# A change to a kernel

A Trainium2 kernel in raw Bass. Each change is traced through the code before it is run; then its result is given, and at the end why.

## The inputs

From the reference program:

~~~python
D_MODEL = 1024
BATCH = 1
SEQ = 256
DEPTH = 2
HEAD_DIM = 64
MLA_HEADS = D_MODEL // 2 // HEAD_DIM
MLA_NOPE = 64
MLA_ROPE = 32
MLA_QK = MLA_NOPE + MLA_ROPE
MLA_V = HEAD_DIM
Q_LORA = 3 * D_MODEL // 8
KV_LORA = D_MODEL // 4
ROPE_THETA = 10000.0
Q_BLOCK = 128
DIL_HEADS = D_MODEL // 2 // HEAD_DIM
DIL_HD = HEAD_DIM
DIL_PATTERNS = ((128, 1), (512, 4), (2048, 16))
DIL_Q_BLOCK = 64
N_BUCKETS = 32
MAX_DIST = 1024
MIX_WIDTH = MLA_HEADS * MLA_V + DIL_HEADS * DIL_HD
IN_SPLITS = (Q_LORA, KV_LORA, MLA_ROPE, DIL_HEADS * DIL_HD, DIL_HEADS * DIL_HD, DIL_HEADS * DIL_HD)
IN_WIDTH = sum(IN_SPLITS)
D_FF = 2816
CONV_W = 3
EPS = 1e-6
GRID_W = 64
CTX_LEN = 256
ATTN_W = D_MODEL // 2
N_Q_HEADS = ATTN_W // HEAD_DIM
N_KV_HEADS = max(1, N_Q_HEADS // 4)
GQA_GROUP = N_Q_HEADS // N_KV_HEADS
KV_W = N_KV_HEADS * HEAD_DIM
ROPE_AXIS_DIM = HEAD_DIM // 2
FOURIER_W = D_MODEL // 4
FOURIER_GROUPS = 4
FOURIER_GROUP_DIM = FOURIER_W // FOURIER_GROUPS
HYENA_BANDS = 16
def setup_inputs(seed=0):
    out = dict(first_inputs(seed))
    for name, value in second_inputs(seed + 1).items():
        if name != "x":
            out[name + "_2"] = value
    return out
def setup_inputs(seed=0):
    import zlib
    import numpy as np
    out = dict(_drawn_inputs(seed))
    spreads = {}
    factors = {'attn_norm': 7.655,
     'g_cq': 8.0,
     'g_ckv': 8.0,
     'g_mla_q': 8.0,
     'g_mla_k': 8.0,
     'g_dil_q': 8.0,
     'g_dil_k': 8.0,
     'conv_b': 5.238,
     'g_pre_mix_2': 3.54,
     'g_post_mix_2': 16.594,
     'g_post_ffn_2': 20.339,
     'g_q_2': 8.0,
     'g_k_2': 8.0,
     'b_hy_conv_2': 30.431,
     'hy_b1_2': 6.263,
     'hy_fr1_2': 8.0,
     'hy_b2_2': 4.174,
     'hy_fr2_2': 8.0,
     'b_ffn_conv_2': 7.129,
     'g_pre_ffn_2': 3.62}
    for name, (base, spread) in spreads.items():
        noise = np.random.default_rng([zlib.crc32(name.encode()), seed]).standard_normal(out[name].shape)
        drawn = base * np.exp(spread * noise) if base else spread * noise
        out[name] = jnp.asarray(drawn.astype(out[name].dtype))
    for name, factor in factors.items():
        out[name] = (out[name] * factor).astype(out[name].dtype)
    return out
~~~

## The kernel

This version passes the check below. Parts that the changes do not touch are left out, as marked.

~~~python
from contextlib import ExitStack
import numpy as np
import concourse.bass as bass
from concourse import mybir
F32 = mybir.dt.float32
I32 = mybir.dt.int32
FR = mybir.dt.float32r
ALU = mybir.AluOpType
ACT = mybir.ActivationFunctionType
AX_X = mybir.AxisListType.X
P = 128
SEQ, D, L = 256, 1024, 2
KD = D // P
NT = SEQ // P
HEADS, HD, MQK, ROPE = 8, 64, 96, 32
QL, KVL = 384, 256
DFF = 2816
NJ = DFF // P
# ... lines 19 to 31 left out
PIECES = 3
# ... lines 33 to 46 left out
def constants():
# ... lines 48 to 86 left out
    row, col = np.repeat(np.arange(4), 64), np.tile(np.arange(64), 4)
# ... lines 88 to 92 left out
def build(nc, A, out, known):
    ctx = ExitStack()
    def sb(name, shape, dt=F32):
        return ctx.enter_context(nc.sbuf_tensor(name, shape, dt))
    def sem(name):
        return ctx.enter_context(nc.semaphore(name))
    with ctx:
        ring = sb("ring", [P, SLOTS, CH])
        xs = sb("xs", [P, 4, D])
# ... lines 102 to 111 left out
        rr = sb("rr", [P, 16])
# ... lines 113 to 127 left out
        mrow = sb("mrow", [P, 512])
# ... lines 129 to 135 left out
        def w_at(off, *shape):
            n = int(np.prod(shape))
            v = W[:, off:off + n]
            names = "abcde"[:len(shape)]
            return v.rearrange("p (%s) -> p %s" % (" ".join(names), " ".join(names)),
                               **{c: s for c, s in zip(names[:-1], shape[:-1])}) if len(shape) > 1 else v
# ... lines 142 to 172 left out
        T0 = 7424
# ... lines 174 to 176 left out
        hy = w_at(T0 + 4096, 6, 512)
        bqT = w_at(T0 + 7168, 5, 512)
        sqb = w_at(T0 + 7168, 4, 10, HD)
        rot = w_at(T0 + 7168, 4, 512)
        sqk = w_at(T0 + 9728, 4, 2, HD)
        rotk = w_at(T0 + 10240, 4, 128)
        fraw = w_at(T0 + 6144, NT, 2, SEQ)
        fsum = w_at(T0 + 9728, NT, 2, SEQ)
        act2 = w_at(T0, NJ, 512)
# ... lines 186 to 191 stand in the diff
        act_split = sem("act_split")
        first_high = sem("first_high")
        first_split = sem("first_split")
        block_done = sem("block_done")
        feat_high = sem("feat_high")
        pick_made = sem("pick_made")
        gain_rows_in = sem("gain_rows_in")
        gains_in = sem("gains_in")
        piece_high = sem("piece_high")
# ... lines 201 to 203 left out
        V_free = sem("V_free")
        S_full = sem("S_full")
        S_free = sem("S_free")
# ... lines 207 to 236 left out
        out_stored = sem("out_stored")
        half_stored = sem("half_stored")
# ... lines 239 to 244 stand in the diff
        row_max = sem("row_max")
        rows_in = sem("rows_in")
        rows_normalised = sem("rows_normalised")
# ... lines 248 to 253 left out
        table_spread = sem("table_spread")
        vector_step = sem("vector_step")
# ... lines 256 to 262 stand in the diff
               filter_ready, "gain1_in": gain1_in, "gain_row_in": gain_row_in, "first_gain_in": first_gain_in, "gate_cols": gate_cols, "gate_stored": gate_stored, "gate_in": gate_in, "query_heads": query_heads, "key_heads": key_heads, "fourier_sum": fourier_sum, "fourier_out": fourier_out,
               "head_squares": head_squares, "hyena_out": hyena_out, "hyena_prod": hyena_prod, "hyena_value": hyena_value, "hyena_high": hyena_high, "fourier_high": fourier_high,
               "hyena_u": hyena_u, "ident_in": ident_in, "latent_norm": latent_norm, "mla_heads":
               mla_heads, "ones_written": ones_written,
               "out_stored": out_stored, "head_sums": head_sums, "probs_ready": probs_ready, "residual_updated":
               residual_updated, "rope_in": rope_in, "row_max": row_max, "rows_in": rows_in,
# ... lines 269 to 277 left out
        def mark(cat, *key, by=1):
            count[cat] = count.get(cat, 0) + by
            marks[(cat,) + key] = count[cat]
            if cat in ("V_free", "S_free"):
                marks[(cat,) + key] = marks[("n", cat[0]) + key] + 1
            return by
        def at(cat, *key):
            return known.get((cat,) + key, 1)
        def bank(kind, *key):
            n = known.get(("n", kind) + key, 0)
            return (PSV if kind == "V" else PSS)[:, n % 4, :]
        gate_dram = nc.dram_tensor("gate_scratch", [L, 3, 16, P], F32, kind="Internal").ap()
        mix_dram = nc.dram_tensor("mix_scratch", [L, 16, P], F32, kind="Internal").ap()
# ... lines 291 to 308 left out
        first_piece = {}
# ... lines 310 to 356 left out
        MOD2 = [{"start": [0], "heads": [], "pairs": {0: 1, 2: 2, 4: 3, 6: 4, 8: 5}, "ffn": [8], "end": [10]},
# ... lines 358 to 363 left out
        HY = (2, 3, 4, 5, 0, 1)
# ... lines 365 to 405 left out
        def piece_views(p):
            i, (ks, cs), _ = pieces[p]
            k, n = ks.stop - ks.start, cs.stop - cs.start
            hi, lo = (t[:, p % PIECES, 0:k * n].rearrange("p (k n) -> p k n", k=k) for t in (wH, wL))
            return slot_view(i)[:, ks, cs], hi, lo
        def same_section(p, q):
            while pieces[q][2] != pieces[p][2]:
# ... lines 413 to 419 stand in the diff
        invf = w_at(14080, 16)
        sarg = view(S2, 0, 2, NT, 16)
        sar2 = view(S2, 64, 2, NT, 16)
        sar3 = view(S2, 128, 2, NT, 16)
        bands = {0: view(xs[:, 2:4, :].rearrange("p a b -> p (a b)"), 0, 5, TOEP), 5: w_at(16512, 3, TOEP)}
# ... lines 425 to 490 left out
        def _(pe):
# ... lines 492 to 551 left out
            def feature_tile(ph, t, x, banks=None):
                for (kind, b), k0 in zip(banks or feature_banks(ph, t), (0, 4)):
                    normalised(ph, t, k0)
                    for k in range(4):
                        settle(pe.matmul(b[:, k * P:(k + 1) * P], x[:, (k0 + k) * P:(k0 + k + 1) * P], ident[:, :], start=k == 0, stop=False,
                                         is_transpose=True, skip_group_check=True))
                    c = 16 + 8 * (t // 2) + k0
                    mm(b.rearrange("p (k n) -> p k n", k=4), shift_rows[:, :], pick[:, c:c + 4].unsqueeze(2).to_broadcast([P, 4, P]),
                       False, True).then_inc(FULL[kind], mark(kind + "_full", ph, "hT", t))
            def to_features2(ph, tiles, cs=(), spare=()):
                for i, c in enumerate(cs):
                    modulation_row(1, c, "S")
                    if i:
                        modulation_col(1, cs[i - 1], "S")
                for n, t in enumerate(tiles):
                    feature_tile(ph, t, xn4[:, t, :] if ph[1:] != (0, "mix") else xn[:, t % 2, :])
                    if cs and n == 1:
                        modulation_col(1, cs[-1], "S")
                    if n < len(spare):
                        keep_clock("V", spare[n])
# ... lines 572 to 609 left out
                banks = [(t, "S", open_("S", ph, "out", 0, t), 512) for t in tiles]
# ... lines 611 to 640 left out
            def tile_split(ntok, *key, head=None):
                w = piece()
                b = open_("V", *key)
                for k in range(KD):
                    if head:
                        have_rows(*head, k)
                    ins = mm3(b[:, 0:ntok], (w[0][:, k, :], w[1][:, k, :]), (hH[:, k, 0:ntok], hL[:, k, 0:ntok]), k == 0, k == KD - 1)
                    block_read(ins, key, k)
                ins.then_inc(V_full, mark("V_full", *key))
                owed.append(piece_used)
# ... lines 651 to 698 left out
            def modulation_row(l, c, kind="V"):
                b = open_(kind, "modrow", l, c)
                for h in range(2):
                    w = chunk()
                    for k in range(4):
                        o = 22 + 32 * (4 * h + k) - 2 * c
                        ins = mm(b[32 * k:32 * k + 32, :], csil[:, o:o + 32], w[:, k, :], h == 0, h == 1)
                        if (h, k) != (1, 3):
                            settle(ins)
                    owed.append(used)
                ins.then_inc(FULL[kind], mark(kind + "_full", "modrow", l, c))
            def modulation_col(l, c, kind="V"):
                if (l, c) not in LAST:
                    return
                pe.wait_ge(FREE[kind], at(kind + "_free", "modrow", l, c))
                b = open_("V", "modcol", l, c)
                for k in range(4):
                    ins = mm(b[:, 24 * k:24 * k + 24], mrow[:, k * P:(k + 1) * P], fold[:, :])
                    if k < 3:
                        settle(ins)
                ins.then_inc(V_full, mark("V_full", "modcol", l, c))
# ... lines 720 to 755 left out
            def mix_rows(l):
                pe.wait_ge(gate_cols, at("gate_cols", l, "mix"))
                transposes("V", (("b2", l), "rows"), [(rowc[:, 0:64], slice(0, P))])
            def ffn(ph, ntok, tiles, act):
                for j in range(NJ):
# ... lines 761 to 764 left out
                    for g in range(2):
                        if ntok == SEQ:
                            tile_joint(ph, "up", j, g, head=ph + ("ffn",) if (j, g) == (0, 0) else None)
                        else:
                            tile_split(ntok, ph, "up", j, g, head=(ph + ("ffn",), 3) if (j, g) == (0, 0) else None)
                    if ph[0] == "b1" and j == 0:
                        for c in MOD1[ph[1]]["ffn"]:
                            modulation_col(0, c, "S")
                context = ("b2", 0, "mix")
                ahead = {t: feature_banks(context, t) for t in CONTEXT_AT.values()} if ph == ("b1", L - 1) else {}
# ... lines 775 to 780 stand in the diff
                    if (t, h) == (0, 0):
                        if ahead and j in CONTEXT_AT:
                            c = CONTEXT_AT[j]
                            feature_tile(context, c, xn[:, c % 2, :], ahead[c])
                        pe.wait_ge(act_split if j else first_split, at("act_split" if j else "first_split", ph, j))
                    c, n = slice(t * P, (t + 1) * P), slice(h * 512, (h + 1) * 512)
                    ins = mm3(b[:, :], (hH[:, j % KD, c], hL[:, j % KD, c]), (w[0][:, 0, n], w[1][:, 0, n]), j == 0, j == NJ - 1)
                    if j == NJ - 1:
                        ins.then_inc(FULL[kind], mark(kind + "_full", ph, "down", t, h))
# ... lines 790 to 862 left out
            for l in range(L):
                ph = ("b2", l)
                last = l == L - 1
# ... lines 866 to 872 stand in the diff
                                                    slice((2 * e + c) * P, (2 * e + c + 1) * P)) for e in range(2) for c in range(2)])
                def hyena_forward(s):
# ... lines 875 to 880 left out
                def hyena_back(s):
                    pe.wait_ge(hyena_prod, at("hyena_prod", ph, s))
                    b = open_("V", ph, "y", s)
                    for ri in range(2):
                        for c in range(2):
# ... lines 886 to 896 stand in the diff
                transposes("V", (ph, "gates"), [(rowc[:, :], slice(0, P))])
# ... lines 898 to 903 stand in the diff
                for s in range(nt // 2):
                    for t in range(NT):
# ... lines 906 to 994 left out
        def ffn_products(gp, ph, ntok, act, midway=None):
            def product(j):
# ... lines 997 to 1005 left out
                gp.tensor_tensor(act[:, j, 0:ntok], cbuf(2 * j)[:, 0:ntok], cbuf(2 * j + 1)[:, 0:ntok], ALU.mult).then_inc(ffn_act, mark("ffn_act", ph, j))
            def split(j):
                gp.wait_ge(ffn_act, at("ffn_act", ph, j))
                if j < KD - 1:
                    gp.wait_ge(block_done, at("block_done", ph, j))
                if j == KD - 1:
                    gp.wait_ge(V_full, at("V_full", ph, "up", NJ - 1, 1))
                if j >= KD:
                    gp.wait_ge(piece_used, first_piece[ph, "down"] + j - KD + 1)
# ... lines 1015 to 1017 left out
                gp.tensor_tensor(lo, a, hi.bitcast(F32), ALU.subtract).then_inc(act_split, mark("act_split", ph, j))
            for j in range(NJ - 2):
                product(j)
            for j in range(NJ):
# ... lines 1022 to 1026 left out
                if midway and j == midway[0]:
                    gp.wait_ge(act_split, at("act_split", ph, j))
                    midway[1]()
        @block.gpsimd
        def _(gp):
            def load(o, i, cat, *key):
                gp.dma_start(o, i).then_inc(SEM[cat], mark(cat, *key, by=16))
# ... lines 1034 to 1046 left out
            load(cs2[:, :, :, :], A["k_cs2"], "rope_in", "all")
            def head_gains(l):
                for j, nm in enumerate(("g_q_2", "g_k_2")):
                    load(gq2[:, j, :], A[nm][l:l + 1, :].to_broadcast([P, HD]), "gains_in", l)
            def store_mix_rows(l):
                gp.wait_ge(V_free, at("V_free", ("b2", l), "rows"))
# ... lines 1053 to 1059 stand in the diff
                if l:
                    gp.wait_ge(mla_heads, at("mla_heads", ("b1", l - 1)))
                for j, nm in enumerate(("g_mla_q", "g_mla_k")):
                    load(gq1[:, j, :], A[nm][l:l + 1, 64:MQK].to_broadcast([P, ROPE]), "gain1_in", l)
# ... lines 1064 to 1091 left out
                if l < L - 1:
                    gp.wait_ge(rows_normalised, at("rows_normalised", ("b1", l, "ffn"), 1))
# ... lines 1094 to 1105 left out
            for l in range(L):
# ... lines 1107 to 1115 left out
                if l:
                    gp.wait_ge(residual_updated, at("residual_updated", ("b2", l - 1), "ffn", 3))
# ... lines 1118 to 1126 left out
                load(gain_rows[:, 0:sides, :], rows_of(gate_dram[l, 2], sides), "gain_rows_in", l, "ffn")
                gp.wait_ge(residual_updated, at("residual_updated", ph, "mix", 2 * sides - 1))
                load(gg[:, 0:sides, :], rows_of(gate_dram[l, 1], sides), "gate_in", ph, "ffn")
                if l < L - 1:
                    head_gains(l + 1)
                def next_gains():
# ... lines 1133 to 1138 stand in the diff
            newest = [ident_in, at("ident_in", "all")]
            def step():
# ... lines 1141 to 1143 left out
            def told(cat, *key):
                by = mark(cat, *key)
                newest[0], newest[1] = SEM[cat], marks[(cat,) + key]
                return by
# ... lines 1148 to 1171 left out
            def splits_to(q, ahead=PIECES - 1):
                q = same_section(q, min(q + ahead, len(pieces) - 1))
                while split_n[0] <= q:
                    p = split_n[0]
                    split_n[0] += 1
                    raw, hi, lo = piece_views(p)
                    v.wait_ge(piece_high, p + 1)
                    v.tensor_tensor(lo, raw, hi.bitcast(F32), ALU.subtract).then_inc(piece_split, told("piece_split", p))
            def split_out(dst, src, cat, *key):
# ... lines 1181 to 1183 left out
                return v.tensor_tensor(hL[:, k, c], src, hH[:, k, c].bitcast(F32), ALU.subtract).then_inc(SEM[cat], told(cat, *key))
# ... lines 1185 to 1206 left out
                v.tensor_tensor(shift_rows[32:64, :], b[32:64, 0:P], shift_rows[32:64, :].bitcast(F32), ALU.subtract).then_inc(V_free, told("V_free", *key))
            def gate_half(ph, what, stage_, t, h):
                kind, key, n = "SV"[h] if what == "out" else "VS"[t % 2], (ph, what, h, t) if what == "out" else (ph, what, t, h), slice(h * 512, (h + 1) * 512)
                v.wait_ge(gate_in, at("gate_in", ph, stage_))
                v.wait_ge(sum_of_squares, at("sum_of_squares", ph, "post", stage_, t, *(() if h else ("half",))))
                v.tensor_tensor(mixo[:, t, n], bank(kind, *key), gg[:, t // 2, n], ALU.mult).then_inc(FREE[kind], told(kind + "_free", *key))
            def residual(ph, what, stage_, t):
                kind, key = ("V", (ph, what, 1, t)) if what == "out" else ("VS"[t % 2], (ph, what, t, 1))
                v.wait_ge(root_ready, at("root_ready", ph, "post", stage_, t))
                inverse1(4 + t)
                v.wait_ge(FREE[kind], at(kind + "_free", *key))
                v.scalar_tensor_tensor(xs[:, t, :], mixo[:, t, :], rr[:, 4 + t:5 + t], xs[:, t, :], ALU.mult, ALU.add).then_inc(residual_updated, told("residual_updated", ph, stage_, t))
# ... lines 1219 to 1226 stand in the diff
                    v.scalar_tensor_tensor(x, xs[:, t, :], rr[:, t:t + 1], gain_rows[:, t // 2, :], ALU.mult, ALU.mult).then_inc(rows_normalised, told("rows_normalised", ph, t))
            def low_features2(ph, t, cs=(), parts=(0, 4)):
                c = slice(t * P, (t + 1) * P)
                for k0 in parts:
                    kind = "VS"[k0 // 4]
                    v.wait_ge(feat_high, at("feat_high", ph, t, k0))
                    for m in cs:
                        v.wait_ge(S_free, at("S_free", "modrow", 1, m))
                    v.tensor_tensor(hL[:, k0:k0 + 4, c], bank(kind, ph, "hT", t).rearrange("p (k n) -> p k n", k=4), hH[:, k0:k0 + 4, c].bitcast(F32),
                                    ALU.subtract).then_inc(FREE[kind], told(kind + "_free", ph, "hT", t))
            def transition(ph, what, stage_, nph, first, cs):
# ... lines 1238 to 1249 left out
                normalise2(nph, nt - 1, xn4[:, nt - 1, :])
                for c in cs[:-1]:
                    modulation_col(1, c)
                for k0 in (0, 4):
                    for t in range(nt):
                        low_features2(nph, t, cs, (k0,))
# ... lines 1256 to 1261 stand in the diff
                v.wait_ge(vector_step, steps[0])
                v.scalar_tensor_tensor(t, y, ss[:, c:c + 1], y, ALU.mult, ALU.mult).then_inc(vector_step, step())
# ... lines 1264 to 1266 left out
            def add_down(ph, t, h):
                kind = "VS"[t]
                v.wait_ge(FULL[kind], at(kind + "_full", ph, "down", t, h))
                x = xs[:, t, h * 512:(h + 1) * 512]
                v.tensor_tensor(x, x, bank(kind, ph, "down", t, h), ALU.add).then_inc(FREE[kind], told(kind + "_free", ph, "down", t, h))
# ... lines 1272 to 1276 left out
            def normalise1(ph, l, t):
# ... lines 1278 to 1283 left out
                if t == halved(ph):
                    v.scalar_tensor_tensor(xn[:, t, 0:512], xs[:, t, 0:512], rr[:, t:t + 1], gain_row[:, 0:512], ALU.mult, ALU.mult).then_inc(rows_normalised, told("rows_normalised", ph, t, "half"))
                    v.scalar_tensor_tensor(xn[:, t, 512:D], xs[:, t, 512:D], rr[:, t:t + 1], gain_row[:, 512:D], ALU.mult, ALU.mult).then_inc(rows_normalised, told("rows_normalised", ph, t))
                else:
                    v.scalar_tensor_tensor(xn[:, t, :], xs[:, t, :], rr[:, t:t + 1], gain_row, ALU.mult, ALU.mult).then_inc(rows_normalised, told("rows_normalised", ph, t))
            def low_features1(ph, cs):
                for kind, k0 in (("V", 0), ("S", 4)):
                    for t in range(NT):
                        c = slice(t * P, (t + 1) * P)
                        v.wait_ge(feat_high, at("feat_high", ph, t, k0))
                        for m in cs:
                            v.wait_ge(S_free, at("S_free", "modrow", 0, m))
                        v.tensor_tensor(hL[:, k0:k0 + 4, c], bank(kind, ph, "hT", t).rearrange("p (k n) -> p k n", k=4), hH[:, k0:k0 + 4, c].bitcast(F32),
                                        ALU.subtract).then_inc(FREE[kind], told(kind + "_free", ph, "hT", t))
            def attention(ph, units, l, mods, heads, early):
                n = len(units) // 2
                for p in range(n + 2):
                    heads(p)
                    for i in (2 * p, 2 * p + 1) if p < n else ():
# ... lines 1303 to 1305 left out
                        if u["bias"] is not None:
                            v.wait_ge(V_full, at("V_full", ph, "score", i))
                            if i >= 4:
                                v.wait_ge(S_full, at("S_full", ph, "pT", i - 4))
# ... lines 1310 to 1363 left out
            def modulation_row(l, c):
                v.wait_ge(V_full, at("V_full", "modrow", l, c))
                b = bank("V", "modrow", l, c)
                if (l, c) in FIRST:
                    v.tensor_copy(mrow[:, :], b).then_inc(V_free, told("V_free", "modrow", l, c))
                    return
                kind = "S" if (l, BEHIND[l, c]) in S_ROWS else "V"
                v.wait_ge(FREE[kind], at(kind + "_free", "modrow", l, BEHIND[l, c]))
                v.tensor_tensor(mrow[:, :], mrow[:, :], b, ALU.add).then_inc(V_free, told("V_free", "modrow", l, c))
            def modulation_col(l, c):
                if (l, c) not in LAST:
                    return
                g = LAST[l, c]
                cuts = [0] + [i for i in range(1, len(g)) if g[i] != g[i - 1] + 1] + [len(g)]
                v.wait_ge(V_full, at("V_full", "modcol", l, c))
                m = COL["b_mod_2"] + 48 * l
                for i, j in zip(cuts, cuts[1:]):
                    a, z = g[i], g[j - 1] + 1
                    ins = v.tensor_tensor(modc[:, l, :, 4 * a:4 * z].rearrange("p v (c k) -> p v c k", k=4),
                                          bank("V", "modcol", l, c)[:, 0:96].rearrange("p (k c v) -> p v c k", k=4, v=2)[:, :, a:z, :],
                                          colp[:, m + 4 * a:m + 4 * z].rearrange("p (c k) -> p c k", k=4).unsqueeze(1).to_broadcast([P, 2, z - a, 4]),
                                          ALU.add)
                ins.then_inc(V_free, told("V_free", "modcol", l, c))
# ... lines 1387 to 1420 left out
                v.tensor_tensor(hL[:, 0, 0:ntok], act[:, 0, 0:ntok], hH[:, 0, 0:ntok].bitcast(F32), ALU.subtract).then_inc(first_split, told("first_split", ph, 0))
# ... lines 1422 to 1443 left out
                        taps(b[g], cbuf(2 * j + g)[:, 0:ntok], ntok, None, col(wname, l * 132 + 88 + u), False).then_inc(V_free, told("V_free", ph, "up", j, g))
# ... lines 1445 to 1500 left out
            for l in range(L):
# ... lines 1502 to 1515 left out
                    v.tensor_copy(o, b[:, :].rearrange("p (h d) -> p h d", h=8)).then_inc(V_free, told("V_free", ph, "in", i, 0))
# ... lines 1517 to 1519 left out
                v.tensor_copy(lat[:, 0, 0:QL], b[:, 0:QL]).then_inc(V_free, told("V_free", ph, "in", 0, 0))
# ... lines 1521 to 1531 left out
                v.tensor_copy(qk[:, 0, 8:16, 64:96], b[:, KVL:KVL + ROPE].unsqueeze(1).to_broadcast([P, 8, ROPE])).then_inc(V_free, told("V_free", ph, "in", 1, 0))
# ... lines 1533 to 1613 left out
                if l == L - 1:
                    nph = ("b2", 0, "mix")
# ... lines 1616 to 1625 left out
            for l in range(L):
                ph = ("b2", l)
                last = l == L - 1
                nt = 2 if last else 4
                ntok = nt * P
                if l == 0:
                    nph = ph + ("mix",)
# ... lines 1633 to 1643 left out
                def finish():
                    for t in range(NT):
# ... lines 1646 to 1650 left out
                        v.wait_ge(FREE[kind], at(kind + "_free", ph, "down", t, 1))
                        for h in range(2):
                            n = slice(h * 512, (h + 1) * 512)
                            v.scalar_tensor_tensor(xs[:, t, n], mixo[:, t, n], rr[:, 4 + t:5 + t], xs[:, t, n], ALU.mult, ALU.add).then_inc(residual_updated, told("residual_updated", ph, "ffn", t, h))
# ... lines 1655 to 1670 left out
                def hyena_gate(s):
# ... lines 1672 to 1681 left out
                    v.tensor_tensor(h2_[:, :, SEQ - 1:P - 1:-1], even, odd, ALU.subtract).then_inc(V_free, told("V_free", ph, "y", s))
                    v.wait_ge(V_free, at("V_free", ph, "y", s))
                    v.tensor_tensor(h2_, h2_, hy[:, 0:2, c], ALU.mult).then_inc(hyena_value, told("hyena_value", ph, s))
                def hyena_low(s):
                    c = slice(s * SEQ, (s + 1) * SEQ)
# ... lines 1687 to 1694 stand in the diff
                    c = hy[:, m, 0:ntok]
                    taps(b, c, ntok, col("w_hy_conv_2", 18 * l + m), None, True).then_inc(vector_step, step())
                    v.wait_ge(vector_step, steps[0])
                    taps(b, c, ntok, None, col("w_hy_conv_2", 18 * l + 12 + m), False).then_inc(V_free, told("V_free", ph, "hy", m))
# ... lines 1699 to 1703 left out
                    if m == 5:
                        v.wait_ge(V_free, at("V_free", ph, "hy", 5))
                        for s in range(nt // 2):
                            c = slice(s * SEQ, (s + 1) * SEQ)
                            v.tensor_tensor(hy[:, 4:6, c], hy[:, 2:4, c], hy[:, 4:6, c], ALU.mult).then_inc(vector_step, step())
                        v.wait_ge(vector_step, steps[0])
                        for s in range(nt // 2):
                            a, z = s * SEQ, (s + 1) * SEQ
                            low, high = hy[:, 4:6, a:a + P], hy[:, 4:6, z - 1:a + P - 1:-1]
                            v.tensor_tensor(hy[:, 2:4, a:a + P], low, high, ALU.add)
                            v.tensor_tensor(hy[:, 2:4, a + P:z], low, high, ALU.subtract).then_inc(hyena_u, told("hyena_u", ph, s))
                    if m == 0:
# ... lines 1716 to 1721 stand in the diff
                splits_to(first_piece[ph, "q"] + 3)
                for t in range(0, nt, 2):
# ... lines 1724 to 1737 left out
                def head_scales(x, t0, t1, h0, h1_, j):
                    v.tensor_tensor(x, x, inv[:, t0:t1, h0:h1_].unsqueeze(3).to_broadcast([P, t1 - t0, h1_ - h0, HD]), ALU.mult).then_inc(vector_step, step())
                    v.wait_ge(vector_step, steps[0])
                    v.wait_ge(gains_in, at("gains_in", l))
                    v.tensor_tensor(x, x, gq2[:, j, :].unsqueeze(1).unsqueeze(1).to_broadcast([P, t1 - t0, h1_ - h0, HD]), ALU.mult).then_inc(vector_step, step())
# ... lines 1743 to 1774 left out
                    v.tensor_copy(bqT[:, 0:4, t * P:(t + 1) * P], b[:, :].rearrange("p (k n) -> p k n", k=4)).then_inc(V_free, told("V_free", ph, "bqT", t))
# ... lines 1776 to 1790 left out
                if last:
                    ffn_taps_joint(ph, "w_ffn_conv_2", l)
                else:
                    ffn_taps(ph, ntok, "w_ffn_conv_2", l)
                splits_to(first_piece[ph, "down"] + NJ - 1, 0)
# ... lines 1796 to 1802 stand in the diff
                if bias is not None:
                    return ac.activation(o, i, ACT.Identity, scale=scale, bias=bias)
                if scale is not None:
                    return ac.activation(o, i, ACT.Copy, scale=scale)
                return ac.activation(o, i, ACT.Copy)
            split_n = [0]
            def splits_to(q, ahead=PIECES - 1):
                q = same_section(q, min(q + ahead, len(pieces) - 1))
                while split_n[0] <= q:
                    p = split_n[0]
                    split_n[0] += 1
                    raw, hi, lo = piece_views(p)
                    i = pieces[p][0]
                    if pieces[p - 1][0] != i or p == 0:
                        ac.wait_ge(loaded[i % SLOTS], 32 * (i // SLOTS + 1))
                    if p >= PIECES:
                        ac.wait_ge(piece_used, p - PIECES + 1)
                    copy(hi, raw).then_inc(piece_high, mark("piece_high", p))
            squared = []
            def sumsq(x, n, c, *key):
                if squared:
                    ac.wait_ge(sum_of_squares, at("sum_of_squares", *squared[-1]))
                squared.append(key)
                ac.activation(junk[:, 0:n], x, ACT.Square, accum_out=ss[:, c:c + 1]).then_inc(sum_of_squares, mark("sum_of_squares", *key))
                ac.wait_ge(sum_of_squares, at("sum_of_squares", *key))
                ac.activation(root[:, c:c + 1], ss[:, c:c + 1], ACT.Sqrt, scale=1.0 / n, bias=eps_col[:, 0:1])
                ac.activation(ss[:, c:c + 1], ss[:, c:c + 1], ACT.Identity, scale=-0.5 / n, bias=eps_col[:, 3:4]).then_inc(root_ready, mark("root_ready", *key))
# ... lines 1830 to 1834 left out
            def half_sum(x, b, *key):
# ... lines 1836 to 1841 left out
                ac.activation(half[:, b:b + 1], half[:, b:b + 1], ACT.Identity, scale=1.0 / D, bias=eps_col[:, 0:1]).then_inc(sum_of_squares, mark("sum_of_squares", *squared[-1]))
            def other_half(x, c, b, *key):
# ... lines 1844 to 1848 left out
                ac.activation(ss[:, c:c + 1], ss[:, c:c + 1], ACT.Identity, scale=-0.5 / D, bias=half[:, 4 + b:5 + b]).then_inc(root_ready, mark("root_ready", *key))
            def post_half(ph, what, stage_, t, h):
                kind, bk, key = "SV"[h] if what == "out" else "VS"[t % 2], (ph, what, h, t) if what == "out" else (ph, what, t, h), (ph, "post", stage_, t)
                ac.wait_ge(FULL[kind], at(kind + "_full", *bk))
                if h:
                    other_half(bank(kind, *bk), 4 + t, t, *key)
                else:
                    half_sum(bank(kind, *bk), t, *key)
            def transition(ph, what, stage_, nph, first, cs):
                nt = 4 if ph[1] == 0 else 2
                last_key = (ph, what, 0, nt - 1) if what == "out" else (ph, what, nt - 1, 1)
                def norm(t):
                    ac.wait_ge(residual_updated, at("residual_updated", ph, stage_, t))
                    sumsq(xs[:, t, :], D, t, nph, t)
                def row(i):
# ... lines 1864 to 1866 left out
                    ac.wait_ge(S_full, at("S_full", "modrow", 1, cs[i]))
                    copy(mrow[:, :], bank("S", "modrow", 1, cs[i])).then_inc(S_free, mark("S_free", "modrow", 1, cs[i]))
                for t in range(nt):
                    for h in range(1 if what == "out" else 0, 2):
                        if (t, h) == (nt - 1, 1):
                            splits_to(first, 0)
                        post_half(ph, what, stage_, t, h)
                    if nt == 4 and t in (1, 2):
                        norm(t - 1)
                norm(nt - 2)
                row(0)
# ... lines 1878 to 1883 stand in the diff
                    kind = "VS"[k0 // 4]
                    ac.wait_ge(FULL[kind], at(kind + "_full", ph, "hT", t))
                    copy(hH[:, k0:k0 + 4, c], bank(kind, ph, "hT", t).rearrange("p (k n) -> p k n", k=4)).then_inc(feat_high, mark("feat_high", ph, t, k0))
            def load_table(f):
                ac.activation(root[:, 15:16], eps_col[:, 0:1], f)
            def high_features1(ph, cs):
                for m in cs:
                    ac.wait_ge(S_full, at("S_full", "modrow", 0, m))
                    copy(mrow[:, :], bank("S", "modrow", 0, m)).then_inc(S_free, mark("S_free", "modrow", 0, m))
                for t in range(NT):
                    c = slice(t * P, (t + 1) * P)
                    for kind, k0 in (("V", 0), ("S", 4)):
                        ac.wait_ge(FULL[kind], at(kind + "_full", ph, "hT", t))
                        copy(hH[:, k0:k0 + 4, c], bank(kind, ph, "hT", t).rearrange("p (k n) -> p k n", k=4)).then_inc(feat_high, mark("feat_high", ph, t, k0))
# ... lines 1898 to 1905 left out
            def attention(ph, units, heads=None, early=(0, ()), row=None):
                n = len(units) // 2
                turned = "S" if ph[0] == "b1" else "V"
                for p in range(n + 1):
                    if heads and p in (2, 3):
                        heads(p - 2)
                    for i in (2 * p, 2 * p + 1) if p < n else ():
# ... lines 1913 to 1919 left out
                        else:
                            ac.wait_ge(row_max, at("row_max", ph, i))
                            ac.wait_ge(S_full, at("S_full", ph, "score", i))
# ... lines 1923 to 1989 left out
            for l in range(L):
# ... lines 1991 to 2104 left out
                if l == L - 1:
                    nph = ("b2", 0, "mix")
                    for t in (2, 3):
                        splits_to(first_piece[ph, "down"] + 2 * t, 0)
                        ac.wait_ge(block2_in, at("block2_in", "all"))
                        ac.wait_ge(ffn_act, at("ffn_act", ph, NJ - 1))
# ... lines 2111 to 2115 left out
            for l in range(L):
                ph = ("b2", l)
                last = l == L - 1
                nt = 2 if last else 4
                ntok = nt * P
                if l == 0:
                    nph = ph + ("mix",)
                    ac.wait_ge(V_free, at("V_free", ("b1", L - 1), "down", 0, 1))
                    sumsq(xs[:, 0, :], D, 0, nph, 0)
                    ac.wait_ge(S_free, at("S_free", ("b1", L - 1), "down", 1, 0))
                    half_sum(xs[:, 1, 0:512], 1, nph, 1)
                    splits_to(first_piece[ph, "hy"], 0)
                    ac.wait_ge(S_free, at("S_free", ("b1", L - 1), "down", 1, 1))
                    other_half(xs[:, 1, 512:D], 1, 1, nph, 1)
                    for c in MOD2[l]["start"]:
                        ac.wait_ge(S_full, at("S_full", "modrow", 1, c))
                        copy(mrow[:, :], bank("S", "modrow", 1, c)).then_inc(S_free, mark("S_free", "modrow", 1, c))
                    for t in range(NT):
                        high_features2(nph, t)
                for i, m in enumerate(HY):
                    splits_to(first_piece[ph, "hy"] + i)
                    ac.wait_ge(V_full, at("V_full", ph, "hy", m))
# ... lines 2138 to 2143 stand in the diff
                    b = bank("S", ph, "q", t)
                    copy(bqk[:, t, 0:8, :].rearrange("p (j g) d -> p g j d", g=2),
                              b[:, :].rearrange("p (g j d) -> p g j d", g=2, d=HD)).then_inc(S_free, mark("S_free", ph, "q", t))
                def hyena_high_part(s):
                    ac.wait_ge(hyena_value, at("hyena_value", ph, s))
                    copy(hH[:, 6:8, s * SEQ:(s + 1) * SEQ], htmp.rearrange("p (a n) -> p a n", a=2)).then_inc(hyena_high, mark("hyena_high", ph, s))
# ... lines 2150 to 2157 left out
                for t in range(1, 4, 2):
                    ac.wait_ge(S_full, at("S_full", ph, "kvf", t))
# ... lines 2160 to 2172 left out
                for s in range(nt // 2):
                    ac.wait_ge(S_full, at("S_full", ph, "fl", s))
                    copy(fg[s].rearrange("p f n -> p (f n)"), bank("S", ph, "fl", s)).then_inc(S_free, mark("S_free", ph, "fl", s))
                if not last:
                    hyena_high_part(1)
                for s in range(nt // 2):
                    ac.wait_ge(S_full, at("S_full", ph, "fd", s))
                    b = bank("S", ph, "fd", s)
                    copy(fy[s].rearrange("p f n -> p (f n)"), b[:, :]).then_inc(S_free, mark("S_free", ph, "fd", s))
                ac.wait_ge(S_full, at("S_full", ph, "bkT"))
                copy(bqT[:, 4, :], bank("S", ph, "bkT")).then_inc(S_free, mark("S_free", ph, "bkT"))
                for s in range(nt // 2):
                    ac.wait_ge(S_full, at("S_full", ph, "fo", s))
                    b = bank("S", ph, "fo", s).rearrange("p (f n) -> p f n", f=2)
                    copy(fsum[:, s, :, 0:SEQ:P], b[:, :, 0:P + 1:P])
                    copy(fraw[:, s, :, :], b).then_inc(S_free, mark("S_free", ph, "fo", s))
# ... lines 2189 to 2192 left out
                for t in range(nt):
                    post_half(ph, "out", "mix", t, 0)
                splits_to(first_piece[ph, "out", 1] + 3, 0)
                transition(ph, "out", "mix", ph + ("ffn",), first_piece[ph, "up"], MOD2[l]["ffn"])
                ffn_centre(ph, ntok, "w_ffn_conv_2", "b_ffn_conv_2", l)
# ... lines 2198 to 2204 stand in the diff
            ac.wait_ge(residual_updated, at("residual_updated", ("b2", L - 1), "ffn", 1, 0))
            ac.dma_start(out[0, P:2 * P, 0:512], xs[:, 1, 0:512]).then_inc(half_stored, 16)
# ... lines 2207 to 2226 left out
~~~

## The check

Each version is built for the chip and then run in the instruction-level simulator with its race detector on. The run must end, and the outputs must be finite and agree with the reference within bounds. A version can fail by a data race, a semaphore race, a deadlock, NaN or inf, wrong values, a read of memory that it has not written, or a refusal by the build. The simulator fills memory that was never written with NaN and refuses most reads of bytes that still belong to an earlier tile.

## Change 1, to the kernel above

~~~diff
--- before.py
+++ after.py
@@ -186,6 +186,7 @@
         mixo = w_at(T0, 4, D)
         gain_rows = w_at(T0 + 4096, 2, D)
         xn4 = w_at(T0 + 6144, 4, D)
+        gain_ctx = w_at(T0 + 10240, D)
         PSV = ctx.enter_context(nc.psum_tensor("psv", [P, 4, 512], F32))
         PSS = ctx.enter_context(nc.psum_tensor("pss", [P, 4, 512], F32))
         act_high = sem("act_high")
@@ -239,6 +240,7 @@
         probs_ready = sem("probs_ready")
         residual_updated = sem("residual_updated")
         root_ready = sem("root_ready")
+        context_gain_in = sem("context_gain_in")
         head_sums = sem("head_sums")
         head_roots = sem("head_roots")
         rope_in = sem("rope_in")
@@ -256,7 +258,7 @@
         x_in = [sem("x_in0"), sem("x_in1")]
         gain_row_in = sem("gain_row_in")
         first_gain_in = sem("first_gain_in")
-        SEM = {"block_done": block_done, "act_split": act_split, "first_split": first_split, "feat_high": feat_high, "gain_rows_in": gain_rows_in, "gains_in": gains_in, "piece_high": piece_high,
+        SEM = {"context_gain_in": context_gain_in, "block_done": block_done, "act_split": act_split, "first_split": first_split, "feat_high": feat_high, "gain_rows_in": gain_rows_in, "gains_in": gains_in, "piece_high": piece_high,
                "piece_split": piece_split, "V_full": V_full, "V_free": V_free, "S_full": S_full, "S_free": S_free, "block2_in":
                block2_in, "centre_tap": centre_tap, "cond_silu": cond_silu, "dil_heads": dil_heads,
                "exp_done": exp_done, "ffn_act": ffn_act, "taps_added": taps_added, "low_half": low_half, "filter_abs": filter_abs, "filter_ready":
@@ -413,7 +415,7 @@
                 q -= 1
             return q
         def halved(ph):
-            return 3 if ph in (("b2", 0, "ffn"), ("b2", 1, "mix")) else 1
+            return 3 if ph == ("b2", 0, "ffn") else 1
         relb = ones33[0:33, 0:HEADS]
         hot = w_at(13568, 512)[0:33, :]
         tabrow = w_at(17792, 512)[0:HEADS, :]
@@ -775,6 +777,8 @@
                 opened = {}
                 for (t, h), j, w in piece_order([(t, h) for t in tiles for h in range(2)], NJ, True, True):
                     kind = "VS"[t % 2]
+                    if (ph, t, h, j) == (("b2", 0), 3, 1, NJ - PIECES):
+                        feature_tile(("b2", 1, "mix"), 0, xn4[:, 0, :])
                     if j == 0:
                         opened[t, h] = open_(kind, ph, "down", t, h)
                     b = opened[t, h]
@@ -866,7 +870,11 @@
                 nt = 2 if last else 4
                 ntok = nt * P
                 pe.wait_ge(pick_made, 5)
-                to_features2(ph + ("mix",), range(4 if l else NT), MOD2[l - 1]["end"] if l else MOD2[l]["start"], (0, 6, 0, 2) if l else (0, 4))
+                if last:
+                    feature_tile(ph + ("mix",), 1, xn4[:, 1, :])
+                    modulation_row(1, MOD2[0]["end"][0], "S")
+                else:
+                    to_features2(ph + ("mix",), range(NT), MOD2[l]["start"], (0, 4))
                 def hyena_columns(s):
                     pe.wait_ge(hyena_u, at("hyena_u", ph, s))
                     transposes("V", (ph, "uT", s), [(hy[:, 2 + c, s * SEQ + e * P:s * SEQ + (e + 1) * P],
@@ -886,11 +894,15 @@
                             accum(b[:, (2 * ri + c) * P:(2 * ri + c + 1) * P],
                                   [(hyY[:, f, ri, c * P:(c + 1) * P], dftI[:, 2 * ri + f, :]) for f in range(2)],
                                   "V" if ri and c else None, (ph, "y", s))
-                for m in HY:
-                    tile_split(ntok, ph, "hy", m, head=(ph + ("mix",), 3 if l else 1) if m == HY[0] else None)
+                for i, m in enumerate(HY):
+                    tile_split(ntok, ph, "hy", m, head=(ph + ("mix",), 1) if m == HY[0] else None)
+                    if last and i == 0:
+                        modulation_col(1, MOD2[0]["end"][0], "S")
                     if m == 0:
                         for s in range(nt // 2):
                             hyena_columns(s)
+                    if last and i >= 4:
+                        feature_tile(ph + ("mix",), i - 2, xn4[:, i - 2, :])
                 hyena_forward(0)
                 project_split((1, 0, 3, 2)[0:nt], [512] * nt, (ph, "q"))
                 pe.wait_ge(gate_cols, at("gate_cols", l, "ffn"))
@@ -898,6 +910,9 @@
                 hyena_back(0)
                 if not last:
                     hyena_forward(1)
+                if last:
+                    pe.wait_ge(V_free, at("V_free", ph + ("mix",), "hT", 3))
+                    pe.wait_ge(S_free, at("S_free", ph + ("mix",), "hT", 3))
                 project_split(range(4), [512] * nt + [256] * (4 - nt), (ph, "kvf"))
                 if not last:
                     hyena_back(1)
@@ -1053,7 +1068,7 @@
                 load(mix_dram[l], grow[0:16, :], "gate_stored", l, "mix")
             def load_mix_rows(l):
                 gp.wait_ge(gate_stored, at("gate_stored", l, "mix"))
-                load(gain_rows[:, :, :], rows_of(mix_dram[l], 2), "gain_rows_in", l, "mix")
+                load(gain_rows[:, 0:2 - l, :], rows_of(mix_dram[l], 2 - l), "gain_rows_in", l, "mix")
             def rows_of(a, sides):
                 return a[0:8 * sides, :].rearrange("k p -> (k p)").rearrange("(o n) -> o n", o=1).to_broadcast([P, sides * D])
             for l in range(L):
@@ -1133,6 +1148,9 @@
                     store_mix_rows(l + 1)
                     load_mix_rows(l + 1)
                 ffn_products(gp, ph, SEQ if l == L - 1 else 512, act2, None if l == L - 1 else (12, next_gains))
+                if l < L - 1:
+                    gp.wait_ge(act_split, at("act_split", ph, NJ - 1))
+                    load(gain_ctx, mix_dram[l + 1][8:16, :].rearrange("k p -> (k p)").rearrange("(o n) -> o n", o=1).to_broadcast([P, D]), "context_gain_in", "all")
         @block.vector
         def _(v):
             steps = [0]
@@ -1219,8 +1237,14 @@
             def normalise2(ph, t, x):
                 v.wait_ge(root_ready, at("root_ready", ph, t))
                 inverse1(t)
-                v.wait_ge(gain_rows_in, at("gain_rows_in", ph[1], ph[2]))
-                if t == halved(ph):
+                ctx_ = ph == ("b2", 1, "mix") and t >= 2
+                if ctx_:
+                    v.wait_ge(context_gain_in, at("context_gain_in", "all"))
+                else:
+                    v.wait_ge(gain_rows_in, at("gain_rows_in", ph[1], ph[2]))
+                if ctx_:
+                    v.scalar_tensor_tensor(x, xs[:, t, :], rr[:, t:t + 1], gain_ctx, ALU.mult, ALU.mult).then_inc(rows_normalised, told("rows_normalised", ph, t))
+                elif t == halved(ph):
                     v.scalar_tensor_tensor(x[:, 0:512], xs[:, t, 0:512], rr[:, t:t + 1], gain_rows[:, t // 2, 0:512], ALU.mult, ALU.mult).then_inc(rows_normalised, told("rows_normalised", ph, t, "half"))
                     v.scalar_tensor_tensor(x[:, 512:D], xs[:, t, 512:D], rr[:, t:t + 1], gain_rows[:, t // 2, 512:D], ALU.mult, ALU.mult).then_inc(rows_normalised, told("rows_normalised", ph, t))
                 else:
@@ -1256,6 +1280,22 @@
                         if t == 1 and k0 == 0:
                             for c in cs[-1:]:
                                 modulation_col(1, c)
+            def context_later(ph, nph, first):
+                for t in range(NT):
+                    for h in range(2):
+                        gate_half(ph, "down", "ffn", t, h)
+                    residual(ph, "down", "ffn", t)
+                normalise2(nph, 0, xn4[:, 0, :])
+                gate_half(ph, "down", "ffn", 2, 0)
+                normalise2(nph, 1, xn4[:, 1, :])
+                gate_half(ph, "down", "ffn", 2, 1)
+                gate_half(ph, "down", "ffn", 3, 0)
+                low_features2(nph, 0, (), (0,))
+                splits_to(first, 0)
+                gate_half(ph, "down", "ffn", 3, 1)
+                low_features2(nph, 1, (), (0,))
+                low_features2(nph, 0, (), (4,))
+                low_features2(nph, 1, (), (4,))
             def inverse1(c):
                 y, t = rr[:, c:c + 1], nwt[:, 0:1]
                 v.reciprocal(y, root[:, c:c + 1]).then_inc(vector_step, step())
@@ -1687,8 +1727,19 @@
                     v.wait_ge(hyena_value, at("hyena_value", ph, s))
                     v.wait_ge(hyena_high, at("hyena_high", ph, s))
                     v.tensor_tensor(hL[:, 6:8, c], htmp.rearrange("p (a n) -> p a n", a=2), hH[:, 6:8, c].bitcast(F32), ALU.subtract).then_inc(hyena_out, told("hyena_out", ph, s))
+                def context_features(i):
+                    nph, row = ph + ("mix",), MOD2[0]["end"][0]
+                    if i == 0:
+                        modulation_col(1, row)
+                        residual(("b2", 0), "down", "ffn", 3)
+                    if i in (1, 2):
+                        normalise2(nph, i + 1, xn4[:, i + 1, :])
+                    if i >= 4:
+                        low_features2(nph, i - 2, (row,))
                 for i, m in enumerate(HY):
                     splits_to(first_piece[ph, "hy"] + i)
+                    if last and i == 0:
+                        residual(("b2", 0), "down", "ffn", 2)
                     v.wait_ge(V_full, at("V_full", ph, "hy", m))
                     b = bank("V", ph, "hy", m)
                     v.wait_ge(centre_tap, at("centre_tap", ph, "hy", m))
@@ -1716,6 +1767,8 @@
                         for s in range(nt // 2):
                             v.wait_ge(V_full, at("V_full", ph, "uT", s))
                             v.tensor_copy(uT[s].rearrange("p t c -> p (t c)"), bank("V", ph, "uT", s)).then_inc(V_free, told("V_free", ph, "uT", s))
+                    if last:
+                        context_features(i)
                 v.wait_ge(V_free, at("V_free", ph, "hy", 1))
                 v.wait_ge(hyena_u, at("hyena_u", ph, nt // 2 - 1))
                 hyena_products(0)
@@ -1796,7 +1849,7 @@
                 if last:
                     finish()
                     continue
-                transition(ph, "down", "ffn", ("b2", l + 1, "mix"), first_piece[("b2", l + 1), "hy"], MOD2[l]["end"])
+                context_later(ph, ("b2", l + 1, "mix"), first_piece[("b2", l + 1), "hy"])
         @block.scalar
         def _(ac):
             def copy(o, i, scale=None, bias=None):
@@ -1878,6 +1931,26 @@
                 norm(nt - 1)
                 for t, k0 in ((0, 0), (0, 4), (1, 0), (1, 4)) if nt == 2 else ((0, 0), (1, 0), (0, 4), (2, 0), (1, 4), (3, 0), (2, 4), (3, 4)):
                     high_features2(nph, t, (k0,))
+            def context_later(ph, nph, first):
+                for t in range(NT):
+                    for h in range(2):
+                        post_half(ph, "down", "ffn", t, h)
+                context_squares(ph, nph, 0)
+                post_half(ph, "down", "ffn", 2, 0)
+                context_squares(ph, nph, 1)
+                post_half(ph, "down", "ffn", 2, 1)
+                post_half(ph, "down", "ffn", 3, 0)
+                high_features2(nph, 0)
+                splits_to(first, 0)
+                post_half(ph, "down", "ffn", 3, 1)
+                high_features2(nph, 1)
+                row = MOD2[0]["end"][0]
+                ac.wait_ge(S_free, at("S_free", nph, "hT", 1))
+                ac.wait_ge(S_full, at("S_full", "modrow", 1, row))
+                copy(mrow[:, :], bank("S", "modrow", 1, row)).then_inc(S_free, mark("S_free", "modrow", 1, row))
+            def context_squares(ph, nph, t):
+                ac.wait_ge(residual_updated, at("residual_updated", ph, "ffn", t))
+                sumsq(xs[:, t, :], D, t, nph, t)
             def high_features2(ph, t, parts=(0, 4)):
                 c = slice(t * P, (t + 1) * P)
                 for k0 in parts:
@@ -2138,6 +2211,12 @@
                     b = bank("V", ph, "hy", m)
                     ac.activation(hy[:, m, 0:ntok], b[:, 0:ntok], ACT.Identity, scale=col("w_hy_conv_2", 18 * l + 6 + m),
                                       bias=col("b_hy_conv_2", 6 * l + m)).then_inc(centre_tap, mark("centre_tap", ph, "hy", m))
+                    if last and i < 2:
+                        context_squares(("b2", 0), ph + ("mix",), 2 + i)
+                    if last and i >= 4:
+                        high_features2(ph + ("mix",), i - 2)
+                if last:
+                    ac.wait_ge(S_free, at("S_free", ph + ("mix",), "hT", 3))
                 splits_to(first_piece[ph, "q"] + 3)
                 for t in range(1, nt, 2):
                     ac.wait_ge(S_full, at("S_full", ph, "q", t))
@@ -2198,7 +2277,7 @@
                 load_table(ACT.Sqrt)
                 splits_to(first_piece[ph, "down"] + NJ - 1, 0)
                 if not last:
-                    transition(ph, "down", "ffn", ("b2", l + 1, "mix"), first_piece[("b2", l + 1), "hy"], MOD2[l]["end"])
+                    context_later(ph, ("b2", l + 1, "mix"), first_piece[("b2", l + 1), "hy"])
                 for t in range(NT if last else 0):
                     for h in range(2):
                         post_half(ph, "down", "ffn", t, h)
~~~

### Trace

1. The hunks in order.
 - `gain_ctx` is `w_at(T0 + 10240, D)`, columns 17664 to 18688 of `W`.
 - `context_gain_in` is a new semaphore, entered in `SEM`.
 - `halved` gives 1 for `("b2", 1, "mix")`; it gave 3.
 - PE layer-0 down: `feature_tile` 0 of the next phase is placed before (3,1), j = 19.
 - PE layer 1: tile 1 and row 10 first, column 10 after hy 2, tiles 2 and 3 after hy 0 and hy 1, two waits before `kvf`.
 - Pool: one side of `gain_rows` for l = 1, and a DMA into `gain_ctx` after the last split.
 - Vector: `normalise2` branches, `context_later`, `context_features`.
 - Scalar: `context_later`, `context_squares`, two additions in the HY loop, one wait on `S_free`.

2. Space and overlap of `gain_ctx`. `act2` is 22*512 = 11264 columns from 7424, so it ends at 18688, exactly where `gain_ctx` ends. `W` need not grow. The new view lies on act blocks 20 and 21. Could the DMA overwrite an activation still being split? Pool first runs `gp.wait_ge(act_split, at("act_split", ph, NJ - 1))`, and that increment sits on the subtraction that reads `a` and `hi` of block 21. Block 20's increment is earlier in the same counter. The writer of `hi` must have read `a` first, since `lo` takes `hi`; its wait is in lines left out.

3. The DRAM source. `load_mix_rows(1)` ran in `next_gains` on the same queue and waited for `gate_stored`, so `mix_dram[1]` has landed. Rows 8:16 times 128 give 1024 values, the second side. `rows_of(mix_dram[l], 1)` takes rows 0:8 for target `[:, 0:1, :]`. Layer 0 still takes two. The shapes agree, and each load adds 16.

4. Who reads which gain? Tiles 0 and 1 read `gain_rows[:, 0]`; tiles 2 and 3 take `gain_ctx` after `context_gain_in`. Scalar writes `hy[:, 2]` at T0+5120, the old side 1, which nobody reads now. `hy[:, 0]` at T0+4096 is written at i = 4, after V_full of hy 0; PE had by then waited for `rows_normalised` of tile 1, so the last reader of side 0 is done.

5. `xn4` is T0+6144 to T0+10240, and `hy` ends at T0+7168, so hy 4 and hy 5 cover tile 0 only. PE read tile 0 in layer-0 down, ahead of hy 4, and its matmuls complete in order. Tiles 2 and 3, at T0+8192 and T0+9216, lie clear of `hy`. `bqT`, `sqb`, `rot`, `sqk`, `rotk` and `fsum` share those columns, or those of `gain_ctx`. The printed `bqT` and `fsum` writes come after the q or later products, and PE issues q after tile 3. The writers of the square and rotation buffers are not printed.

6. PE inside down. When does (3,1), j = 19 come? The final three pieces are j = 19, 20, 21; `piece_order` is not printed, but the placement fits tile and half outermost over them. Then (0,*), (1,*), (2,*), (3,0) have finished. Tile 0 needs Vector: gates 00, 01, residual 0, gates 10, 11, residual 1, `normalise2` 0. Scalar supplies post halves 00 to 11 and then `context_squares` 0. None needs (3,1), so no cycle arises here.

7. Free counters. `mark` sets a free value to n+1, so frees must come in opening order. Call the four V down banks 0 to 3.
 - V opens: 00, 01, 20, 21, hT0, hT1, hy2, modcol, hy3, hy4, hy5, hy0, uT0, hT2, hy1, hT3. Vector frees: gates 00, 01, 20, 21, low 0, low 1, hy2, `modulation_col`, hy3, hy4, hy5, hy0, uT, low 2, hy1, low 3. The two lists are the same.
 - S opens: 10, 11, 30, 31, hT0, hT1, modrow, hT2, hT3, q1. Vector frees 10 to hT1, with 31 ahead of the S lows.

8. S changes engines three times. Could Scalar's modrow free come before Vector's hT1? Scalar runs `ac.wait_ge(S_free, at("S_free", nph, "hT", 1))` first. Could Vector's hT2 come before modrow? `low_features2(nph, i - 2, (row,))` waits for S_free of the row. Scalar's q1 free is held by the new `S_free` wait for hT3. All three handovers are ordered.

9. Scalar's `splits_to(first, 0)` before post half 31: piece p needs p-3, which is down j = 19, used. PE uses it at (3,1) after tile 0's feature work, which needs nothing Scalar does later. The old transition also split before its last half. Modrow chunks still come between down and hy, so chunk order is unchanged.

10. Layer 1 head. Tile 1 needs `normalise2` 1, whose root comes from `context_squares` 1 after post half 20. With `halved` = 1 Vector marks "half" and full for tile 1, and plain full for 2 and 3. PE's `normalised` body is left out; the shared `halved` is the natural reader.

11. HY loop by hand.
 - i = 0: Vector residual 2; its root was made in layer 0. Scalar centre tap hy2, squares 2. PE hy2, then modcol after Scalar's row free. Vector modcol, residual 3.
 - i = 1: Scalar centre tap hy3, then squares 3, which waits for residual 3. Vector hy3 needs the tap issued before that wait, then normalises 2.
 - i = 2: hy4, normalise 3.
 - i = 4: hy0, uT, tile 2 transposed, high, low. i = 5: hy1, tile 3.
 Every wait points backwards.

12. `mixo` 2 and 3 now live until i = 0, at T0+2048 to T0+4096. Pool's next layer waits for residual 3 before loading the following `gg`; that wait follows the moved residual by its mark. `hy` starts at T0+4096. Other users of these columns, and of `junk`, are in lines left out.

13. hH and hL. Tile 0 features write token columns 0:128 while PE reads 384:512 for (3,1), so the bytes are disjoint. Tiles 2 and 3 write 256:512 after down ended; hy reads only 0:256. `kvf` reads all, after PE's two new waits for hT3. `shift_rows` is next rewritten from transposes that PE issues after tile 3. `mrow`: Scalar's copy waits for S_full of row 10, after any earlier column read on PE.

14. Weighing. No fault follows from the printed lines. The riskiest new access is the DMA into `gain_ctx` over act blocks 20 and 21, closed by the wait on `act_split` of NJ - 1; next is the shared S free counter, closed by the waits in step 8. What remains open is unprinted aliasing of the delayed tiles. The forecast is that the version passes.

Verdict before the run: it passes the check (chance of passing: 77 in 100).

### Result

The version passed the check. It also gave the right result on a Trainium2 chip.

## Why change 1 passed

A near version failed with a semaphore race:

~~~text
SemaphoreRace: DVE (I-13371) waits for semaphore $107 gain_rows_in >= 48, which can be met by Pool (I-10379) (incremented it to 48) and also by Pool (I-10426) (incremented it to 64): on hardware the wait may pass after either.
~~~

From that version to this one:

~~~diff
--- before.py
+++ after.py
@@ -241,4 +241,5 @@
         residual_updated = sem("residual_updated")
         root_ready = sem("root_ready")
+        context_gain_in = sem("context_gain_in")
         head_sums = sem("head_sums")
         head_roots = sem("head_roots")
@@ -258,5 +259,5 @@
         gain_row_in = sem("gain_row_in")
         first_gain_in = sem("first_gain_in")
-        SEM = {"block_done": block_done, "act_split": act_split, "first_split": first_split, "feat_high": feat_high, "gain_rows_in": gain_rows_in, "gains_in": gains_in, "piece_high": piece_high,
+        SEM = {"context_gain_in": context_gain_in, "block_done": block_done, "act_split": act_split, "first_split": first_split, "feat_high": feat_high, "gain_rows_in": gain_rows_in, "gains_in": gains_in, "piece_high": piece_high,
                "piece_split": piece_split, "V_full": V_full, "V_free": V_free, "S_full": S_full, "S_free": S_free, "block2_in":
                block2_in, "centre_tap": centre_tap, "cond_silu": cond_silu, "dil_heads": dil_heads,
@@ -1150,5 +1151,5 @@
                 if l < L - 1:
                     gp.wait_ge(act_split, at("act_split", ph, NJ - 1))
-                    load(gain_ctx, mix_dram[l + 1][8:16, :].rearrange("k p -> (k p)").rearrange("(o n) -> o n", o=1).to_broadcast([P, D]), "gain_rows_in", l + 1, "ctx")
+                    load(gain_ctx, mix_dram[l + 1][8:16, :].rearrange("k p -> (k p)").rearrange("(o n) -> o n", o=1).to_broadcast([P, D]), "context_gain_in", "all")
         @block.vector
         def _(v):
@@ -1238,5 +1239,8 @@
                 inverse1(t)
                 ctx_ = ph == ("b2", 1, "mix") and t >= 2
-                v.wait_ge(gain_rows_in, at("gain_rows_in", ph[1], "ctx" if ctx_ else ph[2]))
+                if ctx_:
+                    v.wait_ge(context_gain_in, at("context_gain_in", "all"))
+                else:
+                    v.wait_ge(gain_rows_in, at("gain_rows_in", ph[1], ph[2]))
                 if ctx_:
                     v.scalar_tensor_tensor(x, xs[:, t, :], rr[:, t:t + 1], gain_ctx, ALU.mult, ALU.mult).then_inc(rows_normalised, told("rows_normalised", ph, t))
~~~

The context gain arrives by a second Pool DMA, and nothing holds that DMA back until Vector has passed its wait for the layer-1 mix load, or until that load has landed. In the near version it incremented `gain_rows_in`, as the layer-1 mix load had: 48 after that load, 64 after the context load. Pool issued it after `act_split` of `NJ - 1`. No wait there requires Vector to have passed its `gain_rows_in >= 48` for tiles 0 and 1, or the mix load to have landed. The message names this wait and both increments. The Trainium skill's DMA page says that with two DMAs in flight on one semaphore, the later one's partial completions can fill the count, so tile 0 could read `gain_rows` before it had landed.

In this version the load increments `context_gain_in`, and only tiles 2 and 3 wait on it: `v.wait_ge(context_gain_in, at("context_gain_in", "all"))`. It has one increment of 16.

The wait at 48 is also kept from the following ffn load: Pool first waits for `residual_updated` of `("b2", l - 1), "ffn", 3`. Vector issues that residual after `normalise2` of tiles 0 and 1. Tiles 2 and 3 normalise after it, and no longer use `gain_rows_in`. The rule comes from the message and the skill page.

The trace in hindsight. The forecast was right, but its reasons only partly reach the risk. Step 4 quotes the separate wait on `context_gain_in`, and step 3 says that each load adds 16. Neither asks what a shared counter would do, and step 14 ranks the overwrite of act blocks 20 and 21 as riskiest.

Recounted: 7424 + 10240 + 1024 = 18688 = 7424 + 22 * 512.

Step 6 guessed the loop order of `piece_order`. Steps 2, 5, 10 and 12 left unprinted lines open: the `hi` writer, the rotation buffers, `normalised`, and other users of `mixo` and `junk`. The pass, in the simulator and on the chip, shows no failure from these.

To carry over. When a change adds a DMA whose completion is counted on a semaphore with earlier loads, check that every wait for the earlier count has passed, or the loads it counts have landed, before the new DMA is issued; otherwise check that it has a semaphore of its own.
